# A change to a kernel

A Trainium2 kernel in Tile. Each change is traced through the code before it is run; then its result is given, and at the end why.

## The inputs

From the reference program:

~~~python
D_MODEL = 1024
BATCH = 1
SEQ = 256
DEPTH = 1
HEAD_DIM = 64
MOBA_HEADS = 8
DSA_HEADS = 8
N_HEADS = MOBA_HEADS + DSA_HEADS
MIX_WIDTH = N_HEADS * HEAD_DIM
MOBA_WIDTH = MOBA_HEADS * HEAD_DIM
DSA_WIDTH = DSA_HEADS * HEAD_DIM
MOBA_BLOCK = 256
MOBA_TOPK = 3
IDX_HEADS = 4
IDX_DIM = 64
DSA_TOPK_MAX = 256
N_BUCKETS = 32
MAX_DISTANCE = 4096
PEER_HEADS = 8
PEER_NKEYS = 128
PEER_EXPERTS = PEER_NKEYS * PEER_NKEYS
PEER_DKEY = 256
PEER_TOPK = 16
Q_CHUNK = 128
T_CHUNK = 128
EPS = 1e-6
PROJ_SIZES = (MOBA_WIDTH, MOBA_WIDTH, MOBA_WIDTH, DSA_WIDTH, DSA_WIDTH, DSA_WIDTH,
              IDX_HEADS * IDX_DIM, IDX_DIM, IDX_HEADS)
PROJ_WIDTH = 3 * MOBA_WIDTH + 3 * DSA_WIDTH + IDX_HEADS * IDX_DIM + IDX_DIM + IDX_HEADS
DEPTH_2 = 2
N_MIXERS = 2
ROPE_THETA = 10000.0
NORM_EPS = 1e-6
Q_BLOCK = 128
NSA_Q_HEADS = D_MODEL // HEAD_DIM
NSA_KV_HEADS = 4
NSA_GROUP = NSA_Q_HEADS // NSA_KV_HEADS
CMP_BLOCK = 32
CMP_STRIDE = 16
CMP_HIDDEN = 4 * HEAD_DIM
SEL_BLOCK = 64
def setup_inputs(seed=0):
    out = dict(first_inputs(seed))
    for name, value in second_inputs(seed + 1).items():
        if name != "x":
            out[name + "_2"] = value
    return out
def setup_inputs(seed=0):
    import zlib
    import numpy as np
    out = dict(_drawn_inputs(seed))
    spreads = {}
    factors = {'norm_attn': 7.068,
     'norm_ffn': 6.368,
     'norm_final': 7.559,
     'nsa_phi_b1_2': 44.17,
     'nsa_phi_b2_2': 41.144,
     'swa_sinks_2': 12.721,
     'ada_b_2': 3.611,
     'norm_g_2': 2.931,
     'nsa_cmp_pe_2': 4.271}
    for name, (base, spread) in spreads.items():
        noise = np.random.default_rng([zlib.crc32(name.encode()), seed]).standard_normal(out[name].shape)
        drawn = base * np.exp(spread * noise) if base else spread * noise
        out[name] = __import__('jax').numpy.asarray(drawn.astype(out[name].dtype))
    for name, factor in factors.items():
        out[name] = (out[name] * factor).astype(out[name].dtype)
    return out
~~~

## The kernel

This version passes the check below. Parts that the changes do not touch are left out, as marked.

~~~python
from collections import deque
import numpy as np
import concourse.bass as bass
from concourse import mybir
from concourse._compat import with_exitstack
F32 = mybir.dt.float32
F32R = mybir.dt.float32r
BF = mybir.dt.bfloat16
I32 = mybir.dt.int32
U32 = mybir.dt.uint32
AF = mybir.ActivationFunctionType
OP = mybir.AluOpType
AX = mybir.AxisListType.X
T, KC = 256, 8
BIG, HUGE, EPS = 1e30, 3e38, 1e-6
NE = 128
LN_EXP = "natural_log_exp_and_others"
RAW = 3
N1 = 48
# ... lines 20 to 24 left out
    at, n = {}, 0
    for name, w in spec:
        at[name] = (n, n + w)
# ... lines 28 to 34 left out
def two_blocks_kernel(ctx, tc, cst, prm, x_in, pos_in, ada1, ada2, win_f, win_v, wout1, wq, subk, pu, pv,
                      nin_f, nin_v, phi1, phi2, nout, sin_f, sout, mup, mdown, out, dump=None):
    nc = tc.nc
    PE, ACT, DVE, POOL, SP = nc.tensor, nc.scalar, nc.vector, nc.gpsimd, nc.sync
    perm = ctx.enter_context(tc.tile_pool(name="perm", bufs=1))
    ring = ctx.enter_context(tc.tile_pool(name="ring", bufs=1))
    psum = ctx.enter_context(tc.tile_pool(name="psum", bufs=1, space=bass.MemoryType.PSUM))
# ... lines 42 to 46 left out
    hhi = perm.tile([128, KC, T], F32R, name="hhi")
    hlo = perm.tile([128, KC, T], F32R, name="hlo")
# ... lines 49 to 54 left out
    mods = perm.tile([128, 3, 48], F32, name="mods")
    aux = perm.tile([128, 64], F32, name="aux")
    eps = perm.tile([128, 1], F32, name="eps")
    prmt = perm.tile([128, P_N], F32, name="prmt")
    pick4 = perm.tile([128, 4], F32, name="pick4")
    rows = perm.tile([128, 512], F32, name="rows")
    wraw = perm.tile([128, RAW, 1024], F32, name="wraw")
    ident, ones_m = cres[:, 0:128], cres[:, 128:256]
# ... lines 63 to 71 left out
    class Arena:
        def __init__(self, start=0, end=NE * T):
            self.at, self.end = start, end
        def __call__(self, *shape):
            n = int(np.prod(shape))
            n += n % 2
            v = big[:, self.at:self.at + n]
            self.at += n
            assert self.at <= self.end, self.at
            return view(v[:, :int(np.prod(shape))], *shape)
        def many(self, count, *shape):
            return [self(*shape) for _ in range(count)]
    def ff(v):
        return v.bitcast(F32)
    def flat(v):
        return v.rearrange("p a b -> p (a b)")
# ... lines 88 to 96 stand in the diff
        def __call__(self):
            self.i += 1
            return self.v[(self.i - 1) % len(self.v)]
    def bank(tag):
        return psum.tile([128, 512], F32, name=f"ps_{tag}", tag=tag, bufs=1 if tag in "yz" else 2)
    bg, credit = deque(), [0.0]
    def later(cost, fn):
        bg.append((cost, fn))
    def tick(us):
        credit[0] = min(credit[0] + us, us)
        while bg and credit[0] > 0:
            cost, fn = bg.popleft()
            credit[0] -= cost
            fn()
    def drain(left=0):
        while len(bg) > left:
            bg.popleft()[1]()
    fills = deque()
    def fill(n=1):
        for _ in range(n):
            if fills:
                fills.popleft()()
# ... lines 119 to 131 stand in the diff
    fw, vw = blocks(win_f), blocks(win_v)
    plan = fw[0:3] + vw[0:4] + fw[3:11] + vw[4:8] + fw[11:]
    plan += blocks(wout1) + blocks(wq)
    bu, bv = blocks(pu), blocks(pv)
    plan += bu[:N1]
# ... lines 137 to 145 stand in the diff
            self.loaded = self.done = self.used = 0
            self.parts = {}
        def load(self):
            while self.loaded < len(plan):
                i = self.loaded - RAW
                if i >= 0 and (self.used <= i if isinstance(plan[i], tuple) else self.done <= i):
                    return
                src = plan[self.loaded]
                SP.dma_start(wraw[:, self.loaded % RAW], src[1] if isinstance(src, tuple) else src)
                self.loaded += 1
        def split(self, upto):
            while self.done < min(upto, len(plan)):
# ... lines 158 to 163 left out
                else:
                    hi = ring.tile([128, 1024], F32R, name="whi", tag="whi", bufs=3)
                    lo = ring.tile([128, 1024], F32R, name="wlo", tag="wlo", bufs=3)
                    ACT.activation(hi, w, AF.Copy)
                    DVE.tensor_tensor(lo, w, ff(hi), op=OP.subtract)
# ... lines 169 to 177 stand in the diff
    def lin(ps):
        w = []
        def part(q):
            if q == 0:
                w.extend(ws.get())
            hi, lo = w
            for k in (2 * q, 2 * q + 1):
                c = slice(k * 128, (k + 1) * 128)
                PE.matmul(ps(), hi[:, c], hhi[:, k], start=(k == 0), stop=False)
                PE.matmul(ps(), hi[:, c], hlo[:, k], start=False, stop=False)
                PE.matmul(ps(), lo[:, c], hhi[:, k], start=False, stop=(k == KC - 1))
        return [lambda q=q: part(q) for q in range(4)]
    def lin_pair_q(done, n=2):
        b = []
        def ps(i):
            if not b:
                b.append(bank("mm"))
            return b[0][:, i * T:(i + 1) * T]
        for i in range(n):
# ... lines 197 to 216 stand in the diff
            tick(us)
        return b
    def lin_tok_q(dst):
        b = []
        def part(g):
            if g == 0:
                b.extend(bank("mm") for _ in range(2))
            hi, lo = ws.get()
# ... lines 225 to 234 left out
        fills.extend([lambda g=g: part(g) for g in range(4)])
# ... lines 236 to 240 left out
    class Acc:
        def __init__(self):
            self.b = [bank("a"), bank("a"), bank("y"), bank("z")]
        def out(self, d):
            return self.b[d // 2][:, (d % 2) * T:(d % 2 + 1) * T]
        def add(self, ah, al, first, last):
            hi, lo = ws.get()
            for d in range(8):
                c, o = slice(d * 128, (d + 1) * 128), self.out(d)
                PE.matmul(o, hi[:, c], ah, start=first and d % 2 == 0, stop=False, skip_group_check=True)
                PE.matmul(o, hi[:, c], al, start=False, stop=False, skip_group_check=True)
                PE.matmul(o, lo[:, c], ah, start=False, stop=last, skip_group_check=True)
    split_i = [0]
    def split_act(a):
        i = split_i[0] % 2
        split_i[0] += 1
# ... lines 257 to 285 stand in the diff
        def turn(self):
            ps = bank("s")
            for a in range(4):
                PE.matmul(ps[:, 0:16].rearrange("p (c a) -> p a c", a=4)[:, a], rows[:, a * 128:(a + 1) * 128],
# ... lines 290 to 307 stand in the diff
            for c in range(4):
                PE.matmul(ps[32 * c:32 * c + 32], ones_m[:, 0:32], self.acc[:, c * 512:(c + 1) * 512],
                          start=True, stop=True, skip_group_check=True)
            ACT.activation(rows, ps, AF.Copy, scale=1024.0)
    class Norm:
        def __init__(self, ar):
            self.sq = Ring(ar.many(4, T))
# ... lines 315 to 328 stand in the diff
            DVE.scalar_tensor_tensor(dst, t, 1.5, dst, op0=OP.add, op1=OP.mult)
    def make_h(nrm, r, b):
        t = [nrm.sq(), None]
        DVE.tensor_tensor(t[0], y[:, 0], r, op=OP.mult)
        for k in range(KC):
            if k + 1 < KC:
                t[(k + 1) % 2] = nrm.sq()
                DVE.tensor_tensor(t[(k + 1) % 2], y[:, k + 1], r, op=OP.mult)
            u, c = t[k % 2], b[:, k:k + 1]
            ACT.activation(hhi[:, k], u, AF.Identity, bias=c)
            DVE.scalar_tensor_tensor(hlo[:, k], u, c, ff(hhi[:, k]), op0=OP.add, op1=OP.subtract)
    def scale1p(dst, m, g):
        DVE.scalar_tensor_tensor(dst, m, 1.0, g, op0=OP.add, op1=OP.mult)
    class Attn:
        def __init__(self, ar):
            self.p, self.pt, self.st = Ring(ar.many(3, 2, 384)), Ring(ar.many(2, 2, 384)), Ring(ar.many(4, 16))
            self.j1 = self.j2 = None
            self.direct, self.kept = False, 0
        def scores(self, j):
            a, b = j["s"] = bank("s"), bank("s")
            PE.matmul(a[:, 0:256], j["q"][:, 0:128], j["kz"][:, :, 0:128], start=True, stop=True)
            PE.matmul(b, j["q"][:, 128:256], flat(j["kz"]), start=True, stop=True)
# ... lines 351 to 357 stand in the diff
                for i in range(2):
                    DVE.tensor_tensor_reduce(p[:, e, QT[i]], nb[e][i], ps[e][i], 1.0, init, OP.add, OP.min,
# ... lines 360 to 387 left out
        def evac(self, j, e):
# ... lines 389 to 392 left out
        def pv(self, j):
# ... lines 394 to 402 left out
            if j["last"]:
                k = j["m"]
                if self.direct:
                    ACT.activation(hhi[:, k], yb[:, 0:T], AF.Copy)
                    DVE.tensor_tensor(hlo[:, k], yb[:, 0:T], ff(hhi[:, k]), op=OP.subtract)
                if dump or not self.direct:
                    ACT.activation(y[:, k], yb[:, 0:T], AF.Copy)
                    self.kept = k + 1
# ... lines 411 to 421 stand in the diff
                self.soft(j)
            elif self.j1:
# ... lines 424 to 433 stand in the diff
    def split_y(k):
        ACT.activation(hhi[:, k], y[:, k], AF.Copy)
        DVE.tensor_tensor(hlo[:, k], y[:, k], ff(hhi[:, k]), op=OP.subtract)
    QT = (slice(0, 128), slice(128, 384))
# ... lines 438 to 441 left out
    cond, mul, iwt, m8, mulp = (aux[:, a:b] for a, b in ((0, 16), (16, 24), (24, 32), (32, 40), (40, 48)))
    ACT.activation(cond, prmt[:, 0:16], AF.Silu)
    ACT.preload_act_table_set(LN_EXP)
    ar = Arena()
    nrm = Norm(ar)
# ... lines 447 to 460 stand in the diff
        POOL.memset(nbr[:, T:384], BIG)
        nbd = dram.tile([16, 384], F32, name="nbd")
        POOL.dma_start(nbd, nbr)
        da = nbd[:]
        return da
    def bias_skew(da):
        SP.dma_start(skew, bass.AP(tensor=da.tensor, offset=da.offset, ap=[[1, 128], [384, 16], [1, T]]))
    def bias_flip(h):
        b = bank("a")
        PE.matmul(b, flip, flat(skew[:, h:h + 2]), start=True, stop=True)
        ACT.activation(flat(nb[:, h:h + 2]), b, AF.Copy)
    nrm.start("mm")
    for k in range(KC):
        nrm.add(x[:, k], k)
# ... lines 475 to 488 stand in the diff
        ACT.activation(hhi[:, k], y[:, k], AF.Identity, bias=mods[:, 0, c], scale=mul[:, c])
        DVE.tensor_scalar(y[:, k], y[:, k], mul[:, c], mods[:, 0, c], op0=OP.mult, op1=OP.add)
        DVE.tensor_tensor(hlo[:, k], y[:, k], ff(hhi[:, k]), op=OP.subtract)
    iq, ik, ikz, rel = ar(2, T), ar(T), ar(2, T), ar(2, 2 * T)
    wk, selp = ar.many(2, 384), ar(384)
    POOL.memset(ikz, 0.0)
    ACT.activation(flat(iq), lin_pair(outer=True), AF.Copy)
# ... lines 496 to 498 left out
    sq = nrm.sq()
# ... lines 500 to 523 left out
    def idx_round(tt, i):
        o, src, dst = QT[tt], wk[i % 2], wk[(i + 1) % 2]
        DVE.max(m8, src[:, o])
        DVE.match_replace(dst[:, o], m8, src[:, o], -HUGE)
        if i == 7:
            DVE.tensor_scalar(selp[:, o], dst[:, o], -2e38, BIG, op0=OP.is_gt, op1=OP.mult)
    for tt in range(2):
        idx_scores(tt)
# ... lines 532 to 543 stand in the diff
        ACT.activation(q, b[:, T:2 * T], AF.Copy, scale=-0.125)
        for e in range(2):
# ... lines 546 to 613 stand in the diff
    make_h(nrm, rv, mods[:, 0, 24:32])
    ar = Arena(N1 * T)
    sk, io = ar(16, 128), ar(128)
# ... lines 617 to 623 stand in the diff
    c2_ring, eq, sel, den = Ring(ar.many(2, NCAND)), ar.many(2, 128, 16), ar(2, 2, 128), ar(2, 2, 8)
    def top16(src, tmp, val, ind):
        DVE.max(val[:, 0:8], src)
        DVE.max_index(ind[:, 0:8], val[:, 0:8], src)
# ... lines 628 to 630 left out
    def lists(h, s):
        def one(tt, p):
            top16(s[:, 2 * tt + p], s2_ring(), top[:, tt, h, p], idx[:, tt, h, p])
        for tt in range(2):
            for p in range(2):
                later(1.15, lambda tt=tt, p=p: one(tt, p))
    def scores_of(h, qt):
        b = view(bank("a"), 4, 128)
# ... lines 639 to 645 stand in the diff
    prev = None
    for h in range(8):
        b = lin_pair(outer=(h == 0))
        qt = qt_ring()
# ... lines 650 to 715 left out
        later(2.0, lambda tt=tt: candidates(tt))
        for h in range(8):
            later(0.85, lambda tt=tt, h=h: best(tt, h))
        later(0.3, lambda tt=tt: softmax_a(tt))
    for tt in range(2):
        later(0.5, lambda tt=tt: softmax_b(tt))
# ... lines 722 to 725 left out
        later(0.3, lambda tt=tt: turn(tt))
    def up_block(us=0):
        b = bank("mm")[:, 0:T]
        for i, f in enumerate(lin(lambda: b)):
            f()
            if us:
                tick(us / 4)
        return b
    for i in range(N1):
        ACT.activation(act[:, i], up_block(1.45), AF.Gelu)
    drain()
# ... lines 737 to 758 left out
    adas = deque(f for l in range(1) for s in range(3)
                 for f in Ada(1 + l, s, cond[:, 8:16], P("b_ada2", 48 * l + 16 * s, 16)).steps())
    prev = None
    for t0 in range(0, T, 4):
        cur = gate_group(t0)
        if prev:
            gate_apply(*prev)
        prev = cur
        if adas:
            adas.popleft()()
    gate_apply(*prev)
    while adas:
        adas.popleft()()
    if dump:
        dump("gact", act[:, 0:N1])
    tmp_ring = Ring([yf[:, 0:T], yf[:, T:2 * T]])
    ar = Arena(16 * T)
    nrm = Norm(ar)
    rv = ar(T)
    cos, sin, rot, ang, kk = ar(T), ar(T), ar(128), ar(T), ar(T)
    cm, invc, valid, ncmp = ar(T), ar(1), ar(1), ar(30)
# ... lines 780 to 795 stand in the diff
        magic = 12582912.0
        DVE.tensor_scalar(kk, ang, 1 / two_pi, magic, op0=OP.mult, op1=OP.add)
        DVE.tensor_scalar(kk, kk, magic, None, op0=OP.subtract)
# ... lines 799 to 802 left out
            DVE.scalar_tensor_tensor(ang, kk, -c, ang, op0=OP.mult, op1=OP.add)
    def rope_tables_2():
# ... lines 805 to 849 stand in the diff
        dump("sin", sin)
    def scales(l, i):
        scale1p(mulp, mods[:, 1 + l, 16 + 24 * i:24 + 24 * i], ng(l, 2 * i + 1))
# ... lines 853 to 855 left out
    def post_norm(last=False):
# ... lines 857 to 861 left out
        for k in range(KC):
# ... lines 863 to 866 left out
            if last:
                if k % 2:
                    SP.dma_start(out[:, k - 1:k + 1], x[:, k - 1:k + 1])
# ... lines 870 to 915 stand in the diff
            DVE.tensor_tensor(v, b, sin, op=OP.mult)
            if isinstance(dst, tuple):
                for e in range(2):
                    r = slice(e * 64, e * 64 + 64)
                    DVE.tensor_tensor(dst[e][r], u[r], v[r], op=OP.add)
            else:
                DVE.tensor_tensor(dst, u, v, op=OP.add)
# ... lines 923 to 929 stand in the diff
        DVE.tensor_scalar(gf, gf, 1.0, None, op0=OP.add)
        b = bank("a")
        for tt in range(2):
            PE.transpose(b[:, tt * 48:tt * 48 + 48], gf[0:48, tt * 128:tt * 128 + 128], ident[0:48, 0:48])
        DVE.reciprocal(gt.rearrange("p t a b -> p (t a b)"), b[:, 0:96])
        DVE.tensor_scalar(gt[:, 0, 0], gt[:, 0, 0], valid, None, op0=OP.mult)
    raw, x2 = Ring(ar.many(3, 2, T)), [ar(5, T), ar(5, T)]
    ropd = ar(2, T)
    ksz, kwz, vt, qr = ar(2, 2, T), ar(2, 2, T), ar(2, 512), ar(8, T)
# ... lines 939 to 946 left out
    def to_blocks(i, r):
        for c in range(2):
            for e in range(2):
                src = r[e * 64:e * 64 + 64, c]
# ... lines 951 to 973 left out
    def token_v():
        b = view(bank("a"), 4, 128)
        for g in range(4):
            for s in range(2):
                o = 64 * s + 32 * (g % 2)
                for c in range(2):
                    PE.matmul(b[o:o + 15, g, 0:64], hid[:, 1, c, g * 15:g * 15 + 15], p2[1][:, c],
                              start=(c == 0), stop=(c == 1))
                DVE.tensor_tensor(vbd[o:o + 15, g // 2, s, (g % 2) * 64:(g % 2) * 64 + 64], b[o:o + 15, g, 0:64],
                                  P("b2v")[o:o + 15], op=OP.add)
    def evac_raw(b, scale=1.0):
# ... lines 985 to 990 stand in the diff
    r = evac_raw(lin_pair(us=2.2))
    drain()
    to_blocks(1, r)
    to_blocks(0, ropd)
    for dst in (ksz, kwz):
        r = evac_raw(lin_pair(us=2.2))
# ... lines 997 to 1017 stand in the diff
                          start=True, stop=True)
        for tt in range(2):
            DVE.tensor_tensor(dd[:, tt], b[:, tt], ncmp[:, tt * 15:tt * 15 + 15].unsqueeze(1).to_broadcast([128, 4, 15]),
# ... lines 1021 to 1025 left out
        DVE.tensor_reduce(nm, dd, axis=AX, op=OP.min)
        DVE.tensor_tensor(df, df, per_head(nm), op=OP.subtract)
        ACT.activation(dd, dd, AF.Exp, scale=-1.0)
        DVE.tensor_reduce(dn, dd, axis=AX, op=OP.add)
        DVE.reciprocal(sc, dn)
# ... lines 1031 to 1037 stand in the diff
    at = Attn(Arena(0, 16 * T))
    cm_nb = [(cm[:, 128:T], cm)] * 2
    def nsa_jobs(m):
        yb, c = [], m // 4
        def pre(b):
            PE.matmul(b[:, 0:T], vbd[:, c, m % 2], pct[:, m // 2], start=True, stop=False, skip_group_check=True)
        r = []
        for br, kz in ((1, ksz), (2, kwz)):
            o = (br - 1) * 256 + c * 128
            j = dict(q=qr[:, m], kz=kz[:, c], nb=cm_nb, m=m, y=yb, first=(br == 1), last=(br == 2),
                     v=[[vt[:, i, o + e * 64:o + e * 64 + 64] for i in range(2)] for e in range(2)],
                     gate=gt[:, :, br, 2 * m:2 * m + 2].rearrange("p t e -> p e t"))
            if br == 1:
# ... lines 1051 to 1084 stand in the diff
    if dump:
        dump("x3", x)
    ar = Arena(base)
    rope = make_rope(ar)
# ... lines 1089 to 1092 left out
    raw, kz, vt, qr = Ring(ar.many(3, 2, T)), ar(2, T), ar(2, 128), ar(8, T)
# ... lines 1094 to 1102 left out
    at = Attn(ar)
    sw_nb = [(sw[:, 128:T], sw)] * 2
    def swa_job(m):
        return dict(q=qr[:, m], kz=kz, nb=sw_nb, m=m, y=[], first=True, last=True,
                    v=[[vt[:, i, e * 64:e * 64 + 64] for i in range(2)] for e in range(2)],
                    neg_sink=[nsink[:, 2 * m + e:2 * m + e + 1] for e in range(2)],
                    sink=[P("sinks", 2 * m + e, 1) for e in range(2)])
    lin_pair_q(evac_q(0))
# ... lines 1111 to 1131 stand in the diff
def _constants():
    f = np.float32
# ... lines 1134 to 1163 left out
    oh = np.zeros((32, 256), f)
    oh[bucket, np.arange(256)] = -1
# ... lines 1166 to 1209 left out
    gate = nin[:, 2560:2608].reshape(1024, 16, 3)[:, nslot].transpose(0, 2, 1).reshape(1024, 48)
    gate = np.concatenate([gate, np.zeros((1024, 80), f)], 1)
    kd = lambda n: nin[:, 1024 + 256 * n:1280 + 256 * n]
    swi = i["swa_w_in_2"][0]
    phi1 = i["nsa_phi_w1_2"][0].reshape(2, 16, 128, 256).transpose(0, 2, 1, 3)
    phi2 = i["nsa_phi_w2_2"][0].reshape(2, 2, 128, 64).transpose(0, 2, 1, 3)
# ... lines 1216 to 1239 left out
def kernel(**inputs):
# ... lines 1241 to 1245 left out
    for name, a in _layout(inputs).items():
        arrays[f"{name}_dram"] = a = np.ascontiguousarray(a)
        args.append(nc.dram_tensor(f"{name}_dram", a.shape, mybir.dt.from_np(a.dtype), kind="ExternalInput").ap())
# ... lines 1249 to 1254 left out
~~~

## The check

Each version is built for the chip and then run in the instruction-level simulator with its race detector on. The run must end, and the outputs must be finite and agree with the reference within bounds. A version can fail by a data race, a semaphore race, a deadlock, NaN or inf, wrong values, a read of memory that it has not written, or a refusal by the build. The simulator fills memory that was never written with NaN and refuses most reads of bytes that still belong to an earlier tile. Tile gives a tile its slot at its first write; tiles of one tag take their slots in the order in which the code first writes them, while other ready work may be reordered; a deadlock over slots is found when the kernel is built.

## Change 1, to the kernel above

~~~diff
--- before.py
+++ after.py
@@ -88,9 +88,9 @@
     def P(name, lo=0, n=None):
         a, b = PC[name]
         return prmt[:, a + lo:b if n is None else a + lo + n]
-    def const(dst, name, rows=128):
+    def const(dst, name, rows=128, on=SP):
         a, b = CC[name]
-        SP.dma_start(dst, cst[0:rows, a:b])
+        on.dma_start(dst, cst[0:rows, a:b])
     class Ring:
         def __init__(self, views):
             self.v, self.i = list(views), 0
@@ -119,13 +119,17 @@
     def flush():
         while fills:
             fills.popleft()()
+    def warm(n):
+        b = bank("s")
+        for _ in range(n):
+            PE.matmul(b[:, 0:128], ident, ident, start=True, stop=True)
     def blocks(ap):
         return [ap[i] for i in range(ap.shape[0])]
     def mlp_plan(l):
         u, d = blocks(mup[l]), blocks(mdown[l])
-        r = [u[0]]
+        r = u[0:2]
         for i in range(32):
-            r += u[i + 1:i + 2] + [d[i]]
+            r += u[i + 2:i + 3] + [d[i]]
         return r
     def ada_plan(ap, s):
         return [("raw", ap[s, i]) for i in range(16)]
@@ -137,9 +141,9 @@
     for i in range(3):
         plan += ada_plan(ada2[0], i)
     for i in range(NE):
-        plan += [bv[i]] + bu[N1 + i:N1 + i + 1]
+        plan += bu[N1 + i:N1 + i + 1] + [bv[i]]
     fw, vw = blocks(nin_f), blocks(nin_v)
-    plan += fw[0:9] + vw + fw[9:17] + blocks(nout) + mlp_plan(0)
+    plan += fw[0:11] + vw + fw[11:17] + blocks(nout) + mlp_plan(0)
     plan += blocks(sin_f) + blocks(sout) + mlp_plan(1)
     class Stream:
         def __init__(self):
@@ -169,9 +173,9 @@
                     self.parts[self.done] = (hi, lo)
                 self.done += 1
             self.load()
-        def get(self, raw=False):
+        def get(self, raw=False, ahead=3):
             assert raw == isinstance(plan[self.used], tuple), self.used
-            self.split(self.used + 3)
+            self.split(self.used + ahead)
             self.used += 1
             return self.parts.pop(self.used - 1)
     ws = Stream()
@@ -197,20 +201,25 @@
             fills.extend(lin(lambda i=i: ps(i)))
         last = fills.pop()
         fills.append(lambda: (last(), done(b[0])))
+    def lin_outer(n=2):
+        b, w = bank("mm"), []
+        def part(k):
+            if k == 0:
+                w.extend(ws.get(ahead=3 - i) for i in range(n))
+            for i, (hi, lo) in enumerate(w):
+                o, c = b[:, i * T:(i + 1) * T], slice(k * 128, (k + 1) * 128)
+                PE.matmul(o, hi[:, c], hhi[:, k], start=(k == 0 and i == 0), stop=False, skip_group_check=True)
+                PE.matmul(o, hi[:, c], hlo[:, k], start=False, stop=False, skip_group_check=True)
+                PE.matmul(o, lo[:, c], hhi[:, k], start=False, stop=(k == KC - 1), skip_group_check=True)
+        return b, deque((lambda k=k: part(k)) for k in range(KC))
     def lin_pair(n=2, us=1.3, outer=False):
+        if outer:
+            b, parts = lin_outer(n)
+            for f in parts:
+                f()
+                tick(us * n / 8)
+            return b
         b = bank("mm")
-        if outer:
-            w = [ws.get() for _ in range(n)]
-            for k in range(KC):
-                for i, (hi, lo) in enumerate(w):
-                    o, c = b[:, i * T:(i + 1) * T], slice(k * 128, (k + 1) * 128)
-                    last = k == KC - 1
-                    PE.matmul(o, hi[:, c], hhi[:, k], start=(k == 0 and i == 0), stop=False, skip_group_check=True)
-                    PE.matmul(o, hi[:, c], hlo[:, k], start=False, stop=False, skip_group_check=True)
-                    PE.matmul(o, lo[:, c], hhi[:, k], start=False, stop=last, skip_group_check=True)
-                if k % 2:
-                    tick(us * n / 4)
-            return b
         for i in range(n):
             for f in lin(lambda: b[:, i * T:(i + 1) * T]):
                 f()
@@ -257,29 +266,35 @@
         ACT.activation(ahi[:, i], a, AF.Copy)
         DVE.tensor_tensor(alo[:, i], a, ff(ahi[:, i]), op=OP.subtract)
         return ahi[:, i], alo[:, i]
+    class Feed:
+        def __init__(self, src, slots, ahead):
+            self.src, self.slots, self.ahead, self.w = deque(src), Ring(slots), ahead, deque()
+        def load(self):
+            while len(self.w) < self.ahead and self.src:
+                self.w.append(self.slots())
+                SP.dma_start(self.w[-1], self.src.popleft())
+        def get(self):
+            self.load()
+            return [self.w.popleft() for _ in range(2)]
     class Ada:
-        def __init__(self, l, s, cnd, bias, src=None, slots=None, ahead=4, on=SP):
+        def __init__(self, l, s, cnd, bias, feed=None):
             self.m, self.cnd, self.b, self.i = mods[:, l, 16 * s:16 * s + 16], cnd, bias, 0
-            self.src, self.slots, self.ahead, self.on, self.w = src, slots, ahead, on, deque()
-        def load(self):
-            while len(self.w) < self.ahead and self.i + len(self.w) < 16:
-                w = self.slots()
-                self.on.dma_start(w, self.src[self.i + len(self.w)])
-                self.w.append(w)
-        def get(self):
-            if self.slots is None:
-                return ws.get(raw=True)
-            self.load()
-            return self.w.popleft()
+            self.feed = feed
+        def products(self, k, w, half):
+            for c in range(2 * half, 2 * half + len(w) * 2):
+                PE.matmul(self.ps[32 * c:32 * c + 32], self.cnd[:, k:k + 1].to_broadcast([128, 32]),
+                          w[c // 2 - half][:, (c % 2) * 512:(c % 2 + 1) * 512],
+                          start=(k == 0), stop=(k == KC - 1), skip_group_check=True)
         def step(self):
+            if self.i == 0:
+                self.ps = bank("z")
+            self.products(self.i, self.feed.get(), 0)
+            self.i += 1
+        def half_step(self):
             k, half = divmod(self.i, 2)
             if self.i == 0:
                 self.ps = bank("z")
-            w = self.get()
-            for c in range(2):
-                r = (2 * half + c) * 32
-                PE.matmul(self.ps[r:r + 32], self.cnd[:, k:k + 1].to_broadcast([128, 32]), w[:, c * 512:(c + 1) * 512],
-                          start=(k == 0), stop=(k == KC - 1), skip_group_check=True)
+            self.products(k, [ws.get(raw=True, ahead=1)], half)
             self.i += 1
         def evac(self):
             ACT.activation(rows, self.ps, AF.Copy)
@@ -290,18 +305,19 @@
                           pick4, start=True, stop=True)
             DVE.tensor_tensor(self.m, ps[:, 0:16], self.b, op=OP.add)
         def steps(self):
-            return [self.step] * 16 + [self.evac, self.turn]
+            return ([self.step] * KC if self.feed else [self.half_step] * 16) + [self.evac, self.turn]
     class AdaV(Ada):
         def __init__(self, *args, acc, **kw):
             super().__init__(*args, **kw)
             self.acc = acc
         def step(self):
-            k, half = divmod(self.i, 2)
-            w, a, c = self.get(), self.acc[:, half * 1024:(half + 1) * 1024], self.cnd[:, k:k + 1]
-            if k == 0:
-                DVE.tensor_scalar(a, w, c, None, op0=OP.mult)
-            else:
-                DVE.scalar_tensor_tensor(a, w, c, a, op0=OP.mult, op1=OP.add)
+            k, c = self.i, self.cnd[:, self.i:self.i + 1]
+            for half, w in enumerate(self.feed.get()):
+                a = self.acc[:, half * 1024:(half + 1) * 1024]
+                if k == 0:
+                    DVE.tensor_scalar(a, w, c, None, op0=OP.mult)
+                else:
+                    DVE.scalar_tensor_tensor(a, w, c, a, op0=OP.mult, op1=OP.add)
             self.i += 1
         def evac(self):
             ps = bank("s")
@@ -315,14 +331,18 @@
             self.tmp, self.tmp2 = ar(T), ar(T)
         def start(self, tag="s"):
             self.ps = bank(tag)[:, 0:T]
-        def add(self, src, k, n=KC):
+        def square(self, src):
             s = self.sq()
             ACT.activation(s, src, AF.Square)
+            return s
+        def acc(self, s, k, n=KC):
             PE.matmul(self.ps, ones_m, s, start=(k == 0), stop=(k == n - 1))
-        def finish(self, dst, scale=1.0):
-            v, t = self.tmp, self.tmp2
-            ACT.activation(dst, self.ps, AF.Ln, bias=eps, scale=scale)
-            DVE.tensor_scalar(v, self.ps, scale, EPS, op0=OP.mult, op1=OP.add)
+        def add(self, src, k):
+            self.acc(self.square(src), k)
+        def finish(self, dst, scale=1.0, src=None):
+            v, t, src = self.tmp, self.tmp2, self.ps if src is None else src
+            ACT.activation(dst, src, AF.Ln, bias=eps, scale=scale)
+            DVE.tensor_scalar(v, src, scale, EPS, op0=OP.mult, op1=OP.add)
             ACT.activation(dst, dst, AF.Exp, scale=-0.5)
             DVE.tensor_tensor(t, dst, dst, op=OP.mult)
             DVE.scalar_tensor_tensor(t, t, -0.5, v, op0=OP.mult, op1=OP.mult)
@@ -351,7 +371,7 @@
         def soft(self, j):
             (a, b), p, st = j["s"], self.p(), self.st()
             j["p"], j["st"] = p, st
-            nb = j["nb"]() if callable(j["nb"]) else j["nb"]
+            nb = j["nb"]
             ps = [[a[:, e * 128:(e + 1) * 128], b[:, e * 256:(e + 1) * 256]] for e in range(2)]
             for e in range(2):
                 init = j["neg_sink"][e] if "sink" in j else HUGE
@@ -411,11 +431,17 @@
         def split(self):
             self.direct = True
             for k in range(self.kept):
-                later(0.35, lambda k=k: split_y(k))
-        def push(self, j=None, fills=(2, 2)):
+                split_y(k)
+            self.pre = lin_outer()
+            return self.pre
+        def project(self, n):
+            for _ in range(n):
+                self.pre[1].popleft()()
+        def push(self, j=None, fills=(2, 2), proj=(0, 0)):
             if j:
                 self.scores(j)
             fill(fills[0])
+            self.project(proj[0])
             if self.j1:
                 self.transp(self.j1)
             if j:
@@ -424,10 +450,11 @@
                 self.evac(self.j1, 1)
             if self.j1:
                 self.evac(self.j1, 0)
+            tick(1.2)
+            fill(fills[1])
+            self.project(proj[1])
             if j:
                 self.norm(j)
-            tick(1.0)
-            fill(fills[1])
             if self.j2:
                 self.pv(self.j2)
             self.j1, self.j2 = j, self.j1
@@ -447,14 +474,13 @@
     rv = ar(T)
     nb, cm = ar(16, T), ar(T)
     SP.dma_start(x, x_in)
-    ad = Arena(NE * T - 6144 - 8192)
-    slots = Ring(ad.many(8, 1024))
+    feed = Feed([ada1[i, j] for i in range(3) for j in range(16)], Arena(NE * T - 6144 - 6144).many(6, 1024), 6)
     tm = Arena(NE * T - 6144)
     oh, nbr, flip, skew = tm(T), tm(384)[0:16], tm(128), tm(16, T)
+    const(oh[0:32], "onehot", 32, ACT)
+    const(flip, "flip", 128, ACT)
+    const(cm, "causal", 128, ACT)
     def bias_rows():
-        const(oh[0:32], "onehot", 32)
-        const(flip, "flip")
-        const(cm, "causal")
         b = bank("s")
         PE.matmul(b[0:16, 0:T], P("relT")[0:32], oh[0:32], start=True, stop=True)
         ACT.activation(nbr[:, 0:T], b[0:16, 0:T], AF.Copy)
@@ -475,14 +501,20 @@
     nrm.finish(rv)
     for k in range(KC):
         DVE.tensor_tensor(y[:, k], x[:, k], rv, op=OP.mult)
-    adas = [Ada(0, s, cond[:, 0:8], P("b_ada", 16 * s, 16), ada1[s], slots, 7) for s in range(3)]
-    for i, f in enumerate(adas[0].steps()):
+    ada = Ada(0, 0, cond[:, 0:8], P("b_ada", 0, 16), feed)
+    da = None
+    for i, f in enumerate(ada.steps()):
         f()
-        if i == 8:
+        if i == 2:
             da = bias_rows()
-        if i == 15:
+            ws.load()
+        if i == 6:
             ws.split(3)
-    adas[1].load()
+    adas, turns = deque(), deque()
+    for s in (1, 2):
+        a = Ada(0, s, cond[:, 0:8], P("b_ada", 16 * s, 16), feed).steps()
+        adas += a[0:KC]
+        turns += a[KC:]
     scale1p(mul, mods[:, 0, 8:16], P("n_attn"))
     for k in range(KC):
         c = slice(k, k + 1)
@@ -532,12 +564,13 @@
         for i in range(8):
             later((0.45, 0.85)[tt], lambda tt=tt, i=i: idx_round(tt, i))
     flush()
-    at = Attn(ar)
+    tm2 = Arena(NE * T - 6144)
+    at = Attn(tm2)
     q_ring, k_ring = Ring(ar.many(2, T)), Ring(ar.many(2, 2, T))
     for v in k_ring.v:
         POOL.memset(v, 0.0)
-    assert ar.at <= NE * T - 6144 - 8192
-    nbs_ring = Ring(Arena(NE * T - 6144).many(2, 2, 384))
+    assert ar.at <= NE * T - 6144 - 6144, ar.at
+    nbs_ring = Ring(tm2.many(2, 2, 384))
     ready = deque()
     def evac_qk(b):
         q, kz = q_ring(), k_ring()
@@ -546,68 +579,88 @@
             r = slice(e * 64, e * 64 + 64)
             ACT.activation(kz[r, e], b[r, 0:T], AF.Copy)
         ready.append((q, kz))
+    nbs = {}
+    def add_selection(p):
+        t = nbs[p] = nbs_ring()
+        for e in range(2):
+            h = 2 * p + e
+            DVE.tensor_tensor(t[:, e, QT[0]], nb[:, h, 128:T], selp[:, QT[0]], op=OP.add)
+            DVE.tensor_tensor(t[:, e, QT[1]], nb[:, h], selp[:, QT[1]], op=OP.add)
     def t5_job(p):
         q, kz = ready.popleft()
         vt = vm if p < 4 else vd
         c = (p % 4) * 128
-        def nbs():
-            r = [(nb[:, 2 * p + e, 128:T], nb[:, 2 * p + e]) for e in range(2)]
-            if p < 4:
-                return r
-            t = nbs_ring()
-            for e in range(2):
-                for i in range(2):
-                    POOL.tensor_tensor(t[:, e, QT[i]], r[e][i], selp[:, QT[i]], op=OP.add)
-            return [(t[:, e, QT[0]], t[:, e, QT[1]]) for e in range(2)]
-        return dict(q=q, kz=kz, nb=nbs, m=p, y=[], first=True, last=True,
+        if p < 4:
+            bias = [(nb[:, 2 * p + e, 128:T], nb[:, 2 * p + e]) for e in range(2)]
+        else:
+            t = nbs[p]
+            bias = [(t[:, e, QT[0]], t[:, e, QT[1]]) for e in range(2)]
+        return dict(q=q, kz=kz, nb=bias, m=p, y=[], first=True, last=True,
                     v=[[vt[:, i, c + e * 64:c + e * 64 + 64] for i in range(2)] for e in range(2)])
+    lin_pair_q(evac_qk)
     lin_pair_q(evac_qk)
     for h in range(0, 16, 2):
         fill()
         bias_flip(h)
-    flush()
+    feed.load()
+    fill(4)
     for p in range(8):
-        if p == 3:
+        if p == 2:
             lin_tok_q(vd)
-        a = adas[1 + p // 4]
+        if p < 6:
+            lin_pair_q(evac_qk)
+        if p >= 4:
+            drain()
         if p < 7:
-            lin_pair_q(evac_qk)
-            rest = [fills.pop() for _ in range(4)][::-1]
-            fills.extend([a.step, a.step] + rest + [a.step, a.step])
+            front = [turns.popleft()] if p == 4 else []
+            front.append(adas.popleft())
+            rest = [fills.popleft() for _ in range(4)]
+            fills.extendleft((front + rest + [adas.popleft()])[::-1])
+            at.push(t5_job(p), (4 + len(front), 9 if p == 2 else 5))
         else:
-            fills.extend([a.step] * 4)
-        if p % 4 == 3:
-            fills.extend([a.evac, a.turn])
+            at.split()
+            flush()
+            fills.extend(adas)
+            at.push(t5_job(p), (1, 1), proj=(2, 2))
+        if 3 <= p < 7:
+            later(1.1, lambda p=p: add_selection(p + 1))
         if p == 4:
-            drain()
-        n = len(fills)
-        if p == 7:
-            at.split()
-        at.push(t5_job(p), (n // 2, n - n // 2))
-        tick(1.2)
-        flush()
-        tick(1.2)
+            fills.append(turns.popleft())
+        tick(2.4)
+    at.push(proj=(1, 1))
     at.push()
-    at.push()
+    pre = at.pre
     if dump:
         dump("selp", selp)
         dump("y1", y)
     drain()
-    def out_proj(nrm, gate, mul):
+    def proj(nrm, pre, take):
+        pend = []
         for m in range(4):
-            b = lin_pair(outer=(m == 0))
-            for i in range(2):
-                k = 2 * m + i
-                DVE.scalar_tensor_tensor(x[:, k], b[:, i * T:(i + 1) * T], gate[:, k:k + 1], x[:, k],
-                                         op0=OP.mult, op1=OP.add)
-            if m == 0:
+            if m == 0 and pre:
+                b, parts = pre
+                for f in parts:
+                    f()
+            else:
+                b = lin_pair()
+            if m == 1:
                 nrm.start()
-            for i in range(2):
-                k = 2 * m + i
-                nrm.add(x[:, k], k)
-                ACT.activation(y[:, k], x[:, k], AF.Copy, scale=mul[:, k:k + 1])
+            for v, k in pend:
+                nrm.acc(v, k)
+            src = [take(2 * m + i, b[:, i * T:(i + 1) * T]) for i in range(2)]
+            pend = [(nrm.square(src[i]), 2 * m + i) for i in range(2)]
+        warm(4)
+        for v, k in pend:
+            nrm.acc(v, k)
+    def out_1(k, b):
+        DVE.scalar_tensor_tensor(x[:, k], b, mods[:, 0, 16 + k:17 + k], x[:, k], op0=OP.mult, op1=OP.add)
+        ACT.activation(y[:, k], x[:, k], AF.Copy, scale=mul[:, k:k + 1])
+        return x[:, k]
+    while turns:
+        turns.popleft()()
     scale1p(mul, mods[:, 0, 32:40], P("n_ffn"))
-    out_proj(nrm, mods[:, 0, 16:24], mul)
+    proj(nrm, pre, out_1)
+    warm(12)
     nrm.finish(rv)
     if dump:
         dump("x1", x)
@@ -617,7 +670,7 @@
     POOL.dma_start(sk, subk)
     const(io, "iota")
     DVE.tensor_copy(iota, io)
-    qt_ring, s_ring, s2_ring = Ring(ar.many(2, 2, T)), Ring(ar.many(3, 4, 128)), Ring(ar.many(2, 128))
+    qt_ring, s_ring, s2_ring = Ring(ar.many(2, 2, T)), Ring(ar.many(8, 4, 128)), Ring(ar.many(2, 128))
     top, idx, idxf = ar(2, 8, 2, 16), ar(2, 8, 2, 16).bitcast(U32), ar(2, 8, 2, 16)
     cand, gs, pos = ar(2, 8, NCAND), ar(2, 8, 16), ar(2, 8, 16).bitcast(U32)
     pf, ra, rb, step = (ar(2, 8, 16) for _ in range(4))
@@ -639,7 +692,6 @@
         for tt in range(2):
             for p in range(2):
                 PE.matmul(b[:, 2 * tt + p], qt[:, p, tt * 128:tt * 128 + 128], sk[:, 2 * h + p], start=True, stop=True)
-        drain(4)
         s = s_ring()
         ACT.activation(s, b, AF.Copy)
         lists(h, s)
@@ -780,16 +832,17 @@
     base = ar.at
     p1, p2, posi = [ar(16, 256), ar(16, 256)], [ar(2, 64), ar(2, 64)], ar(T).bitcast(I32)
     base_nsa = ar.at
-    accs, slots = Arena(0, 16 * T).many(2, 2048), Ring(Arena(16 * T).many(4, 1024))
+    accs = Arena(0, 16 * T).many(2, 2048)
+    feed = Feed([ada2[1, i, j] for i in range(3) for j in range(16)], Arena(16 * T).many(4, 1024), 4)
     assert ar.at < 110 * T
-    adas = deque()
-    for s in range(3):
-        adas += AdaV(2, s, cond[:, 8:16], P("b_ada2", 48 + 16 * s, 16), ada2[1, s], slots, 2, ACT,
-                     acc=accs[s % 2]).steps()
+    adas = [AdaV(2, s, cond[:, 8:16], P("b_ada2", 48 + 16 * s, 16), feed, acc=accs[s % 2]).steps() for s in range(3)]
+    turns = deque(f for a in adas for f in a[KC:])
+    adas = deque(f for a in adas for f in a[0:KC])
     def rope_tables():
         SP.dma_start(posi, pos_in[0].partition_broadcast(128))
         for dst, name in ((rot, "rot"), (cm, "causal"), (invc, "inv"), (valid, "valid"), (ncmp, "cmp")):
             const(dst, name)
+    def rope_tables_1():
         DVE.tensor_copy(ang, posi)
         DVE.tensor_scalar(ang, ang, invc, None, op0=OP.mult)
         two_pi = 2 * np.pi
@@ -805,45 +858,63 @@
         ACT.activation(sin, ang, AF.Sin, scale=0.5)
         ACT.activation(kk, ang, AF.Sin, scale=0.25)
         ACT.preload_act_table_set(LN_EXP)
+    def rope_tables_3():
         DVE.tensor_tensor(cos, sin, sin, op=OP.mult)
         DVE.tensor_scalar(cos, cos, -2.0, 1.0, op0=OP.mult, op1=OP.add)
         DVE.tensor_tensor(kk, kk, kk, op=OP.mult)
         DVE.tensor_scalar(kk, kk, -4.0, 2.0, op0=OP.mult, op1=OP.add)
         DVE.tensor_tensor(sin, sin, kk, op=OP.mult)
-    def load_phi():
-        for i in range(2):
-            POOL.dma_start(p1[i], phi1[i])
-            POOL.dma_start(p2[i], phi2[i])
+    def load_phi(j):
+        i, m = divmod(j, 4)
+        SP.dma_start(p1[i][:, 4 * m:4 * m + 4], phi1[i, :, 4 * m:4 * m + 4])
+        if m == 3:
+            SP.dma_start(p2[i], phi2[i])
     ng = lambda l, i: P("ng2", (l * 4 + i) * 8, 8)
-    once = {NE - 8: rope_tables, NE - 6: rope_tables_2, NE - 10: load_phi}
+    once = {NE - 13: rope_tables, NE - 10: rope_tables_1, NE - 7: rope_tables_2, NE - 4: rope_tables_3}
+    for j in range(8):
+        once[66 + 6 * j if j else 116] = lambda j=j: load_phi(j)
+    late = {}
     acc = Acc()
     nxt = split_act(act[:, 0])
     for i in range(NE):
-        cur, nxt = nxt, (split_act(act[:, i + 1]) if i + 1 < NE else None)
-        acc.add(*cur, first=(i == 0), last=(i == NE - 1))
         if N1 + i < NE:
             t = tmp_ring()
             ACT.activation(t, up_block(), AF.Gelu)
             DVE.tensor_tensor(act[:, N1 + i], act[:, N1 + i], t, op=OP.mult)
-        if i >= 34 and adas and (i % 8 != 7 if i < NE - N1 else i % 3 == 0):
-            if adas[0].__name__ != "step":
-                adas.popleft()()
+        cur, nxt = nxt, (split_act(act[:, i + 1]) if i + 1 < NE else None)
+        acc.add(*cur, first=(i == 0), last=(i == NE - 1))
+        if i >= 32 and adas and i % 5 in ((0, 2) if i < NE - N1 else (0,)):
             adas.popleft()()
-        if i in once:
-            once[i]()
-    assert not adas
+            if len(adas) % KC == 0:
+                late[i + 1], late[i + 2] = turns.popleft(), turns.popleft()
+        for f in (once.get(i), late.get(i)):
+            if f:
+                f()
+    assert not adas and not turns
     scale1p(mul, mods[:, 1, 8:16], ng(0, 0))
+    DVE.tensor_tensor(mul, mul, P("n_fin"), op=OP.mult)
+    nrm2 = Norm(Arena(0, 16 * T))
+    rv2, vv = Arena(8 * T).many(2, T)
     nrm.start()
+    nrm2.start()
     for k in range(KC):
         DVE.scalar_tensor_tensor(x[:, k], acc.out(k), mods[:, 0, 40 + k:41 + k], x[:, k], op0=OP.mult, op1=OP.add)
         nrm.add(x[:, k], k)
+        t = nrm2.sq()
+        ACT.activation(t, x[:, k], AF.Square, scale=P("n_fin", k, 1))
+        nrm2.acc(t, k)
+        ACT.activation(y[:, k], x[:, k], AF.Copy, scale=mul[:, k:k + 1])
+    warm(16)
     nrm.finish(rv)
-    nrm.start()
+    DVE.tensor_tensor(vv, rv, rv, op=OP.mult)
+    DVE.tensor_tensor(vv, vv, nrm2.ps, op=OP.mult)
+    nrm2.finish(rv2, src=vv)
+    DVE.tensor_tensor(rv2, rv2, rv, op=OP.mult)
+    make_h(nrm, rv2, mods[:, 1, 0:8])
     for k in range(KC):
-        DVE.scalar_tensor_tensor(x[:, k], x[:, k], P("n_fin", k, 1), rv, op0=OP.mult, op1=OP.mult)
-        nrm.add(x[:, k], k)
-        ACT.activation(y[:, k], x[:, k], AF.Copy, scale=mul[:, k:k + 1])
+        later(0.4, lambda k=k: DVE.scalar_tensor_tensor(x[:, k], x[:, k], P("n_fin", k, 1), rv, op0=OP.mult, op1=OP.mult))
     if dump:
+        drain()
         dump("xa", x)
         dump("mods", mods)
         dump("cos", cos)
@@ -870,46 +941,49 @@
             else:
                 nrm.add(x[:, k], k)
                 ACT.activation(y[:, k], x[:, k], AF.Copy, scale=mul[:, k:k + 1])
+                warm(1)
     def pre_norm(l, i):
+        warm(12)
         nrm.finish(rv)
         make_h(nrm, rv, mods[:, 1 + l, 24 * i:8 + 24 * i])
-    def mixer_out(l):
+    def mixer_out(l, pre):
+        def take(k, b):
+            DVE.tensor_scalar(y[:, k], b, mulp[:, k:k + 1], None, op0=OP.mult)
+            return b
         scales(l, 0)
-        for m in range(4):
-            b = lin_pair(outer=(m == 0))
-            if m == 0:
-                nrm.start()
-            for i in range(2):
-                k = 2 * m + i
-                nrm.add(b[:, i * T:(i + 1) * T], k)
-                ACT.activation(y[:, k], b[:, i * T:(i + 1) * T], AF.Copy, scale=mulp[:, k:k + 1])
+        proj(nrm, pre, take)
+        warm(8)
         post_norm()
     def mlp(l):
         pre_norm(l, 1)
         ar = Arena(base)
-        rl, sq = Ring(ar.many(2, T)), Ring(ar.many(2, T))
+        rl, sq = Ring(ar.many(2, T)), Ring(ar.many(3, T))
         scales(l, 1)
         def up(b):
             t, s = rl(), sq()
             ACT.activation(t, b, AF.Relu)
             DVE.tensor_tensor(s, t, t, op=OP.mult)
-            return split_act(s)
+            return s
         b = lin_pair(outer=True)
         acc = Acc()
-        cur, nxt = up(b[:, 0:T]), up(b[:, T:2 * T])
-        acc.add(*cur, first=True, last=False)
-        for i in range(1, 32):
-            cur, nxt = nxt, (up(up_block()) if i < 31 else None)
-            acc.add(*cur, first=False, last=(i == 31))
+        s = deque(up(b[:, i * T:(i + 1) * T]) for i in range(2))
+        nxt = split_act(s.popleft())
+        for i in range(32):
+            if i < 30:
+                s.append(up(up_block()))
+            cur, nxt = nxt, (split_act(s.popleft()) if s else None)
+            acc.add(*cur, first=(i == 0), last=(i == 31))
         nrm.start()
         for k in range(KC):
             nrm.add(acc.out(k), k)
             DVE.tensor_scalar(y[:, k], acc.out(k), mulp[:, k:k + 1], None, op0=OP.mult)
+        if l == 0:
+            warm(8)
         post_norm(last=(l == 1))
     def make_rope(ar):
         tr, t1 = Ring(ar.many(2, T)), Ring(ar.many(2, T))
         def rope(src, dst):
-            b = bank("a")[:, 0:T]
+            b = bank("mm")[:, 0:T]
             PE.matmul(b, rot, src, start=True, stop=True)
             u, v = tr(), t1()
             DVE.tensor_tensor(u, src, cos, op=OP.mult)
@@ -923,7 +997,6 @@
         return rope
     ar = Arena(base_nsa)
     rope = make_rope(ar)
-    pre_norm(0, 0)
     gt, gf = ar(2, 3, 16), ar(T)
     def gates(b):
         ACT.activation(gf, b[:, 0:T], AF.Exp, scale=-1.0)
@@ -985,6 +1058,12 @@
         r = raw()
         ACT.activation(flat(r), b, AF.Copy, scale=scale)
         return r
+    def evac_q(m):
+        def done(b):
+            r = evac_raw(b, -0.125)
+            for i in range(2):
+                later(0.5, lambda i=i: rope(r[:, i], qr[:, 2 * m + i]))
+        return done
     r = evac_raw(lin_pair(outer=True))
     for c in range(2):
         later(1.1, lambda c=c, r=r: rope(r[:, c], ropd[:, c]))
@@ -997,21 +1076,22 @@
         for c in range(2):
             later(1.4, lambda c=c, r=r, dst=dst: rope(r[:, c], (dst[:, c, 0], dst[:, c, 1])))
     gates(lin_pair(1))
+    evac_q(0)(lin_pair(us=2.2))
     hidden(1)
     hidden(0)
     ACT.preload_act_table_set(LN_EXP)
+    drain()
     lin_tok_q(vt)
+    fill(2)
+    token_v()
     fill()
-    drain()
-    fill()
-    token_v()
     token_k()
     flush()
     if dump:
         dump("kccz", kccz)
         dump("vbd", vbd)
     def compressed(n):
-        b = bank("s")[:, 0:120].rearrange("p (t s n) -> p t s n", t=2, s=4)
+        b = bank("mm")[:, 0:120].rearrange("p (t s n) -> p t s n", t=2, s=4)
         for tt in range(2):
             for i in range(2):
                 PE.matmul(b[:, tt, 2 * i:2 * i + 2], qr[:, 2 * n + i, tt * 128:tt * 128 + 128], kccz[:, n // 2],
@@ -1031,7 +1111,7 @@
         DVE.tensor_tensor(sc, sc, gt[:, :, 0, 4 * n:4 * n + 4], op=OP.mult)
         DVE.tensor_tensor(pc.rearrange("p t s n -> p (t s) n")[:, :, 0:15], df, per_head(sc), op=OP.mult)
     def compressed_t(n):
-        b = bank("a")
+        b = bank("mm")
         for tt in range(2):
             PE.transpose(b[:, tt * 128:tt * 128 + 128], pc[:, tt].rearrange("p a b -> p (a b)"), ident)
         ACT.activation(pct[:, n], b[:, 0:T], AF.Copy)
@@ -1051,34 +1131,39 @@
                 j["pre"] = pre
             r.append(j)
         return r
-    def evac_q(m):
-        def done(b):
-            r = evac_raw(b, -0.125)
-            for i in range(2):
-                later(1.1, lambda i=i: rope(r[:, i], qr[:, 2 * m + i]))
-        return done
-    lin_pair_q(evac_q(0))
-    flush()
+    lin_pair_q(evac_q(1))
+    fill(4)
     for n in range(4):
-        drain()
-        if n < 3:
-            lin_pair_q(evac_q(n + 1))
-        else:
-            at.split()
+        if n < 2:
+            lin_pair_q(evac_q(n + 2))
         compressed(n)
         fill(1)
         jobs = nsa_jobs(2 * n) + nsa_jobs(2 * n + 1)
-        at.push(jobs[0], (1, 1))
-        compressed_t(n)
-        for j in jobs[1:]:
-            at.push(j, (1, 1))
-        flush()
+        if n < 2:
+            at.push(jobs[0], (3, 0))
+            compressed_t(n)
+            at.push(jobs[1], (1, 1))
+            at.push(jobs[2], (1, 0))
+            at.push(jobs[3], (1, 0))
+        elif n == 2:
+            at.push(jobs[0], (3, 0))
+            compressed_t(n)
+            at.split()
+            at.push(jobs[1], proj=(1, 0))
+            at.push(jobs[2], proj=(1, 0))
+            at.push(jobs[3], proj=(1, 1))
+        else:
+            at.push(jobs[0])
+            compressed_t(n)
+            at.push(jobs[1], proj=(1, 0))
+            at.push(jobs[2])
+            at.push(jobs[3], proj=(1, 0))
+        drain()
     at.push()
     at.push()
-    drain()
     if dump:
         dump("y2", y)
-    mixer_out(0)
+    mixer_out(0, at.pre)
     if dump:
         dump("x2", x)
     mlp(0)
@@ -1111,21 +1196,24 @@
     fill()
     drain()
     flush()
-    for n in range(4):
-        drain()
-        if n < 3:
-            lin_pair_q(evac_q(n + 1))
+    for n in range(1, 4):
+        lin_pair_q(evac_q(n))
+    fill(2)
+    drain()
+    fill(2)
+    steps = [(4, 2), (2, 2), (2, 2), (2, 2), (2, 0)]
+    for m in range(8):
+        if m < 5:
+            at.push(swa_job(m), steps[m])
         else:
-            at.split()
-        at.push(swa_job(2 * n), (2, 2))
-        at.push(swa_job(2 * n + 1), (2, 2))
-        flush()
+            if m == 5:
+                at.split()
+            at.push(swa_job(m), proj=((1, 2), (0, 1), (0, 1))[m - 5])
+    at.push(proj=(1, 0))
     at.push()
-    at.push()
-    drain()
     if dump:
         dump("y3", y)
-    mixer_out(1)
+    mixer_out(1, at.pre)
     if dump:
         dump("x4", x)
     mlp(1)
~~~

### Trace

1. Hunks in order.
- `const` gains `on`. `warm` writes a tag "s" bank.
- `mlp_plan`, the PEER plan and the nin plan are reordered. `get` gains `ahead`.
- `lin_outer` splits the outer projection into 8 parts on one "mm" bank.
- `Feed` replaces per-Ada loading. Ada steps take two weight tiles, or a half step through `ws`.
- `Norm` gains `square`, `acc` and `src`. `Attn` gains `project`, and `split` is now immediate.
- The first phase changes its feed slots, `tm2`, selection biases and fill counts. `proj` replaces `out_proj`.
- `s_ring` goes from 3 to 8.
- The PEER loop is reordered, with new `once` and `late` tables. The two norms are fused through `nrm2`.
- `mixer_out` and `mlp` change. `rope` and the compressed steps move to "mm". The NSA and SWA loops get new fill counts.

2. Do consumers follow the new plans?
- PEER trip i runs `up_block` (bu[48+i]) and then `acc.add` (bv[i]). The plan is `bu[N1+i:N1+i+1] + [bv[i]]`. From i=80 only bv remains on both sides.
- The MLP takes u0 and u1 outer, then u2,d0 up to u31,d29, then d30,d31. `u[i+2:i+3] + [d[i]]` gives the same.
- NSA before the token values takes 2+2+2+2+1 blocks plus `evac_q(0)`'s 2, which is 11 (`fw[0:11]`). Six blocks follow `vw`.
- The first phase needs fw[3:11] (pairs 0-3), vw[4:8], then pairs 4-7. Pairs 0 and 1 are queued before the loop, 2 and 3 at p=0 and 1, and `lin_tok_q` comes before pair 4 at p=2. The order agrees.

3. Weight slots: `whi` has 3. `lin_outer` calls get with ahead 3, then 2, so both reach the same upper block and exactly three are live. No other `ws.get` occurs between `split` and `proj` if the fills are empty by then, which steps 4 to 6 test. The raw half step uses `ahead=1`. The lines that load inside `split` are left out, but the old ahead of 3 needed the same just-in-time load, so the smaller ahead asks for less.

4. First-phase fills. 16 are queued, the eight `fill()` and `fill(4)` leave 4 (half of pair 1).
- p=0: 4+8+2=14, push runs 5+5, 4 left; pair 1 is evacuated before p=1 pops it.
- p=2: 4+4+8+2=18, runs 5+9, 4 left; pair 3 and all token parts are done.
- p=4: 15 with the extra turn, runs 6+5, 4 left, then one turn is appended.
- p=5: 5+8+2=15, runs 10, 5 left.
- p=6: 5+2=7, all run, so pair 7 is ready.
- p=7: fills are empty when `at.split()` overwrites `hhi`. `flush()` after it is idle. 14 of 16 ada steps are used and two remain for (1,1).
The turn that writes tag "s" at p=5 lands in the second fill, after `soft`.

5. Does `project` read `hhi[:, k]` before the right data? `pv` of job t is in push t+2.
- First phase: kept=5 at p=7. Parts 0-3 run in push 7, which then writes index 5. Push 8 runs parts 4 and 5. Parts 6 and 7 run in `proj`, after push 9.
- SWA: kept=3 at m=5. Parts 0,1,2 run there, then pv(3). Part 3 runs in push 6, part 4 in push 7 (index 4 came in push 6), part 5 in push 8 (index 5 came in push 7).
- NSA: head pair m is complete in push 2m+3. Split after push 8 has kept=3. Part 0 is in push 9, 1 in push 10, 2 and 3 in push 11 (index 3 came in push 9). Part 4 is in push 13 (index 4 from push 11), part 5 in push 15 (index 5 from push 13). All are written first.

6. NSA and SWA fills.
- NSA: 4 left; n=0: +8, minus 1+3+2+1+1, 4 left; n=1 the same. n=2: 1+3 empties the queue before `at.split()`. `drain()` ends each n, so qr for n+1 is roped.
- SWA: 24 queued, 4 run; then 6,4,4,4,2 empties at m=4, and split comes at m=5. Pair 1 ends in push 0's first fill, pair 2 in push 2's, pair 3 in push 4's. Each is followed by `tick(1.2)`, which runs two ropes of 0.5 even from a credit of -0.3+1.2. qr[2], qr[4] and qr[6] are each written before m=2, 4, 6.

7. Slot cycles on "mm" (2 banks)? `rope` and `compressed` take one while a pair or `pre` holds the other; each is released by its own DVE or ACT reader. `lin_tok_q` holds both. In NSA `drain()` precedes `lin_tok_q(vt)`, so no rope is pending, and `token_v` uses "a". `token_k`'s body is left out and unchanged. In the first phase the token parts of `lin_tok_q(vd)` run contiguously.

8. Slot cycles on "s"? After PEER, `nrm.ps` and `nrm2.ps` hold both, and `warm(16)` is written third, before `nrm.finish` in code. It waits for the readers of `nrm.ps`, an ACT Ln and a DVE tensor_scalar, whose inputs are finished sums. They need nothing from warm, so there is no cycle. Elsewhere `warm` uses the second bank beside one norm. Its result is never read, and `start=True` every time avoids stale bits, which the Trainium skill's page on PSUM says would otherwise drive accumulation.

9. Big-arena overlays in the first phase. Feed: 6*1024=6144 elements ending at NE*T-6144. `tm` uses 256+384+128+4096=4864. `tm2`: 2304+1536+64=3904, plus 1536=5440, below 6144. Attn first writes there after all eight `bias_flip` calls. `nbs_ring` has two entries; nbs[6] reuses nbs[4] after soft(4), and `drain()` at p>=4 runs `add_selection` before `t5_job`. `Feed.get` reloads only the slots popped by the previous get, whose products are already in code.

10. PEER overlays. accs cover act rows 0-15 and feed slots rows 16-31, starting at i=32, when row 32 is already split. Feed overlaps norm scratch, rope tables and p1[0]'s first quarter (28.6T to 32.6T). AdaV steps: 19 up to i=79, then 80,85,90,95,100, making 24; turns land at 101 and 102. `once` loads the first quarter at 116 and the tables at 115. The quarter loaded at 72 covers rows 32-36, long consumed. accs[0] is evacuated before s=2 reuses it only if `late` comes first: step 8 is at i=50 (32,35,37,40,42,45,47,50), turns at 51 and 52, and s=2 starts much later. `assert not adas and not turns` holds.

11. Fused norm: `nrm2.ps` is mean((x*n_fin)^2). Times rv^2 it is the mean square of the final-normed x. `mul` includes n_fin and make_h uses rv2*rv, so h is algebraically the same. The only PSUM operand of the DVE product is `nrm2.ps`; the page on PSUM allows one. The delayed x updates use rv, which is next written in `post_norm`, after NSA drains.

12. `s_ring` grew by 2560 elements; the full sum cannot be formed because lines are left out. The visible parts (12288 start, 2048, 128, 1024, 4096, 4096 and small ones) leave several thousand of 32768. Eight entries give each head its own tile, so dropping `drain(4)` overwrites nothing. MLP `sq` with 3 entries holds at most two waiting plus one read.

13. Weighing: no fault was found. The riskiest access is the early read of `hhi` by `lin_outer` parts; it is closed by `split_y(k)` in `split` and `pv` two pushes before each part. Second is the third "s" bank of `warm(16)`, closed by `nrm.finish` needing only ACT and DVE. The left-out arena sum and `token_k` leave some doubt. The forecast is a pass.

Verdict before the run: it passes the check (chance of passing: 86 in 100).

### Result

The version passed the check.

## Why change 1 passed

A near version deadlocked:

~~~text
DeadlockException: Deadlock detected!
Tile ps_z_1066 (needed by I-1071, InstMatmult from kernel.py::290) is waiting for a slot of tag 'z' of pool 'psum' (bufs=1); all of that tag's slots are held by ps_z_549.
If the tiles on a line above must be live at the same time, raise bufs= for their tag or give some of them another tag.
  line 1329, in kernel: with _tile.TileContext(nc) as tc:
~~~

From that version to this one (the hunks that bear on the fault; 11 others are left out):

~~~diff
--- before.py
+++ after.py
@@ -607,7 +613,9 @@
             drain()
         if p < 7:
-            rest = [fills.popleft() for _ in range(min(len(fills), 4))]
-            fills.extendleft(rest[::-1] + [adas.popleft() for _ in range(2)])
-            at.push(t5_job(p), (6, 8 if p == 2 else 4))
+            front = [turns.popleft()] if p == 4 else []
+            front.append(adas.popleft())
+            rest = [fills.popleft() for _ in range(4)]
+            fills.extendleft((front + rest + [adas.popleft()])[::-1])
+            at.push(t5_job(p), (4 + len(front), 9 if p == 2 else 5))
         else:
             at.split()
@@ -618,5 +626,4 @@
             later(1.1, lambda p=p: add_selection(p + 1))
         if p == 4:
-            fills.append(turns.popleft())
             fills.append(turns.popleft())
         tick(2.4)
~~~

The easiest place to break is the single slot of tag "z" (`bufs=1 if tag in "yz" else 2`). The first `step` of each matmul Ada takes `bank("z")`, and only that Ada's `evac` reads it out into `rows`. The rule, from the message and the code: with all of a tag's slots held, the next tile cannot be first written until the holder's last reader has run. A reader that comes earlier in the code is the safe order. A later one is not always fatal: `warm(16)` in this version is written before the `nrm.finish` that frees its "s" slot, and it passed.

In the near version, p=0 to 3 run the eight steps of the second Ada. At p=4 the first two steps of the third Ada go to the front of `fills`, while the second Ada's `evac` and `turn` are appended only after `at.push`. The third Ada's first matmul therefore waits for a slot whose `evac` comes later: likely `ps_z_1066` behind `ps_z_549`. The message does not name the Adas.

This version builds `front = [turns.popleft()] if p == 4 else []` and then appends the step. After `extendleft` of the reversed list, the queue reads evac, step, four rest parts, step. `turn`, which needs only `rows` and "s", may follow later; it runs at p=5, before the next `evac` rewrites `rows`. The third Ada is emptied by `while turns`, before the later half-step Adas and `Acc` take "z".

On a chip. No chip run of this version is shown, and a pass in the simulator leaves that open.

The trace in hindsight. The forecast was right, but the deciding place was passed over. Step 4 counted the fills correctly, including "runs 6+5" at p=4 with the extra turn, yet checked only tag "s" and never asked whether `evac` precedes the next `bank("z")`. Steps 7 and 8 covered "mm" and "s" only. Recounted: 14 of 16 steps by p=6, 24 AdaV steps ending at i=100, 4864 and 5440 elements in the two overlays. One clause is false: step 13 puts `pv` two pushes before each part, while by step 5's own numbers index 5 in the first phase and indices 3, 4 and 5 in SWA are written only one push before their parts. The order still holds. Step 7 left `token_k` unseen, step 12 the PEER arena sum, and step 3 leaned on unseen `split` lines; the pass settles these for the build and simulator.

To carry over. When steps of a queued job are moved away from the evacuation that ends it, list for each one-slot PSUM tag the order of first writes and last reads, and check that the old tile's reader comes before the next tile's first write, or at least needs nothing that stands behind that write.
